# A change to a kernel

A Trainium2 kernel in Tile for eight cores. Each change is traced through the code before it is run; then its result is given, and at the end why.

## The inputs

From the reference program:

~~~python
D_MODEL = 1024
BATCH = 1
SEQ = 1024
DEPTH = 1
HEAD_DIM = 64
CONV_WIDTH = D_MODEL // 2
CONV_K = 3
N_Q_HEADS = (D_MODEL // 2) // HEAD_DIM
N_KV_HEADS = 2
Q_PER_KV = N_Q_HEADS // N_KV_HEADS
ATTN_WIDTH = N_Q_HEADS * HEAD_DIM
KV_WIDTH = N_KV_HEADS * HEAD_DIM
MIX_WIDTH = CONV_WIDTH + ATTN_WIDTH
IN_WIDTH = 3 * CONV_WIDTH + ATTN_WIDTH + 2 * KV_WIDTH
WINDOW = 128
BLOCK = 128
N_BUCKETS = 32
MAX_DISTANCE = 128
N_EXPERTS = 32
TOP_K = 4
D_FF = D_MODEL
SWIGLU_LIMIT = 7.0
SWIGLU_ALPHA = 1.702
MOE_BLOCK = 128
EPS = 1e-5
kernel_name = "hymba_conv_swa_sink_t5_moe_block"
_drawn_inputs = setup_float32
def setup_float32(seed: int = 0) -> dict:
    key = jax.random.key(0)
    ks = jax.random.split(key, 20)
    f32 = jnp.float32
    nrm = lambda k, shape, s: jax.random.normal(k, shape, f32) * s
    return {
        "x": nrm(ks[0], (BATCH, SEQ, D_MODEL), 1.0),
        "norm_mix": 1.0 + nrm(ks[1], (DEPTH, D_MODEL), 0.02),
        "w_in": nrm(ks[2], (DEPTH, D_MODEL, IN_WIDTH), D_MODEL ** -0.5),
        "b_in": nrm(ks[3], (DEPTH, IN_WIDTH), 0.02),
        "conv_w": nrm(ks[4], (DEPTH, CONV_K, CONV_WIDTH), CONV_K ** -0.5),
        "q_norm": 1.0 + nrm(ks[5], (DEPTH, HEAD_DIM), 0.02),
        "k_norm": 1.0 + nrm(ks[6], (DEPTH, HEAD_DIM), 0.02),
        "sinks": nrm(ks[7], (DEPTH, N_Q_HEADS), 1.0),
        "rel_bias": nrm(ks[8], (N_BUCKETS, N_Q_HEADS), 0.1),
        "out_norm_conv": 1.0 + nrm(ks[9], (DEPTH, CONV_WIDTH), 0.02),
        "out_norm_attn": 1.0 + nrm(ks[10], (DEPTH, ATTN_WIDTH), 0.02),
        "w_out": nrm(ks[11], (DEPTH, MIX_WIDTH, D_MODEL), MIX_WIDTH ** -0.5),
        "b_out": nrm(ks[12], (DEPTH, D_MODEL), 0.02),
        "norm_ffn": 1.0 + nrm(ks[13], (DEPTH, D_MODEL), 0.02),
        "w_router": nrm(ks[14], (DEPTH, D_MODEL, N_EXPERTS), D_MODEL ** -0.5),
        "b_router": nrm(ks[15], (DEPTH, N_EXPERTS), 0.01),
        "w1": nrm(ks[16], (DEPTH, N_EXPERTS, D_MODEL, 2 * D_FF), D_MODEL ** -0.5),
        "b1": nrm(ks[17], (DEPTH, N_EXPERTS, 2 * D_FF), 0.02),
        "w2": nrm(ks[18], (DEPTH, N_EXPERTS, D_FF, D_MODEL), D_FF ** -0.5),
        "b2": nrm(ks[19], (DEPTH, N_EXPERTS, D_MODEL), 0.02),
    }
def setup_float32(seed=0):
    import zlib
    import numpy as np
    out = dict(_drawn_inputs(seed))
    spreads = {}
    factors = {'sinks': 5.325, 'b1': 6.852, 'b2': 7.921}
    for name, (base, spread) in spreads.items():
        noise = np.random.default_rng([zlib.crc32(name.encode()), seed]).standard_normal(out[name].shape)
        drawn = base * np.exp(spread * noise) if base else spread * noise
        out[name] = __import__('jax').numpy.asarray(drawn.astype(out[name].dtype))
    for name, factor in factors.items():
        out[name] = (out[name] * factor).astype(out[name].dtype)
    return out
def setup_inputs():
    return {k: jnp.asarray(v).astype(jnp.bfloat16) for k, v in setup_float32(0).items()}
~~~

## The kernel

This version passes the check below.

~~~python
import math
import numpy as np
import concourse.bass as bass
from concourse import mybir
from concourse.kernels.custom_comms.mesh import tile_mesh_einops_device
ALL = ("core_a", "core_b", "hbm")
F32 = mybir.dt.float32
BF16 = mybir.dt.bfloat16
F16 = mybir.dt.float16
I32 = mybir.dt.int32
U32 = mybir.dt.uint32
U16 = mybir.dt.uint16
ALU = mybir.AluOpType
ACTF = mybir.ActivationFunctionType
AX = mybir.AxisListType
P = 128
D = 1024
C = 256
LIMIT = 256
NE = 4
EPS = 1e-5
ALPHA = 1.702
NEG = -1e30
WARM = 8
AHEAD = 3
GROUPS = [list(range(8))]
def input_shard_spec():
    return {
        "w1": (None, ALL, None, None),
        "b1": (None, ALL, None),
        "w2": (None, ALL, None, None),
        "b2": (None, ALL, None),
    }
def _bucket_onehot():
    m = np.arange(384)
    rel = 255 - m
    n = np.maximum(rel, 0)
    nf = np.maximum(n, 1).astype(np.float32)
    large = 16 + (np.log(nf / np.float32(16)) / np.float32(math.log(128 / 16)) * 16).astype(np.int32)
    large = np.minimum(large, 31)
    b = np.where(n < 16, n, large)
    oh = np.zeros((128, 384), np.float32)
    ok = (rel >= 0) & (rel < 128)
    oh[b[ok], m[ok]] = 1.0
    oh[32, m[~ok]] = 1.0
    return oh
class Region:
    def __init__(self, pool, *ranges):
        self.pool, self.free, self.tags = pool, [list(r) for r in ranges], {}
    def take(self, nbytes):
        nbytes = (nbytes + 31) // 32 * 32
        for r in self.free:
            if r[0] + nbytes <= r[1]:
                r[0] += nbytes
                return r[0] - nbytes
        raise AssertionError((nbytes, self.free))
    def tile(self, shape, dtype, name, tag=None, bufs=1):
        nbytes = int(np.prod(shape[1:])) * (4 if dtype in (F32, I32, U32) else 2)
        if tag is None:
            return self.pool.tile(shape, dtype, name=name, offset=self.take(nbytes))
        if tag not in self.tags:
            self.tags[tag] = [0, [self.take(nbytes) for _ in range(bufs)]]
        turns = self.tags[tag]
        turns[0] += 1
        n = turns[0]
        return self.pool.tile(shape, dtype, name=f"{name}_{n}", offset=turns[1][n % len(turns[1])])
def kernel(tc, ins, outs):
    import ml_dtypes
    nc = tc.nc
    out = outs[0]
    V, S, T, G = nc.vector, nc.scalar, nc.tensor, nc.gpsimd
    x2 = ins["x"][0]
    w_in = ins["w_in"][0]
    pid = nc.partition_id()
    def bc(ap, shape):
        return ap.to_broadcast(shape)
    ident = np.eye(128, dtype=np.float32)
    rev = ident[:, ::-1].copy()
    tri = np.triu(np.ones((128, 128), np.float32), 1)
    ones = np.ones((128, 128), np.float32)
    iota_row = np.tile(np.arange(128, dtype=np.float32), (128, 1))
    cb = np.concatenate([ones, ident, tri], axis=1).astype(ml_dtypes.bfloat16)
    ch = np.concatenate([ident, rev, iota_row], axis=1).astype(np.float16)
    t_of = np.arange(128)[:, None]
    cf = np.concatenate([
        (t_of + 128 * np.arange(8)[None, :]).astype(np.float32),
        np.tile(np.array([[0.0, 128.0 if LIMIT > 128 else 1.0]], np.float32), (128, 1)),
        (1024.0 + t_of + np.array([[0.0, 128.0]])).astype(np.float32),
    ], axis=1).astype(np.float32)
    cb_d = nc.inline_tensor(cb, name="const_bf")
    ch_d = nc.inline_tensor(ch, name="const_f16")
    oh_d = nc.inline_tensor(_bucket_onehot()[:33].astype(ml_dtypes.bfloat16), name="const_oh")
    cf_d = nc.inline_tensor(cf, name="const_f32")
    accs = [nc.dram_tensor(f"moe_acc{n}", (1280, 512), BF16) for n in range(2)]
    u_d = nc.dram_tensor("toeplitz", (8, 384), BF16)
    hg_d = nc.dram_tensor("h2_all", (1024, D), F16)
    from contextlib import ExitStack
    ET = mybir.EngineType
    with ExitStack() as es:
        es.enter_context(tc.manual_schedule(engines={ET.SP, ET.PE, ET.DVE, ET.Activation}))
        keep = es.enter_context(tc.sbuf_pool(name="keep", bufs=1))
        wp = es.enter_context(tc.sbuf_pool(name="weights", bufs=1))
        cbt = keep.tile([P, 384], BF16, name="cbt")
        cht = keep.tile([P, 384], F16, name="cht")
        cft = keep.tile([P, 12], F32, name="cft")
        ones_b, ident_b, tri_b = cbt[:, 0:128], cbt[:, 128:256], cbt[:, 256:384]
        ident_h, rev_h, iota_h = cht[:, 0:128], cht[:, 128:256], cht[:, 256:384]
        tok_tb, hi2, dump = cft[:, 0:8], cft[:, 8:10], cft[:, 10:12]
        EXP_BYTES = 49152
        HG_AT = 2 * EXP_BYTES + 53248
        wi = wp.tile([P, 8, 2304], BF16, name="wi", offset=2 * EXP_BYTES)
        wo = wp.tile([P, 8, D], BF16, name="wo", offset=2 * EXP_BYTES + 36864)
        ph = es.enter_context(ExitStack())
        p0 = Region(wp, (32768, 32768 + 4096))
        pa = Region(wp, (32768 + 4096, EXP_BYTES), (EXP_BYTES, 2 * EXP_BYTES), (HG_AT, HG_AT + 16384))
        pp = ph.enter_context(tc.psum_pool(name="psum_a", bufs=2))
        h2 = p0.tile([P, 8, 128], F16, name="h2")
        vr = p0.tile([P, 32], F32, name="vr")
        x_own = pa.tile([P, D], BF16, name="x_own")
        x_halo = pa.tile([P, D], BF16, name="x_halo")
        halo_row = ((pid + 7) % 8) * 128
        rb = pa.tile([33, 8], BF16, name="rb")
        V.memset(rb[:], NEG)
        oh_b = pa.tile([33, 384], BF16, name="oh_b")
        rows3 = pa.tile([1, 3, D], BF16, name="rows3")
        rows = pa.tile([34, P], BF16, name="rows")
        b_in = ins["b_in"]
        b_row = pa.tile([1, 768], BF16, name="b_row")
        sinks = pa.tile([P, 8], BF16, name="sinks")
        wr = pa.tile([P, 8, 32], BF16, name="wr")
        br = pa.tile([1, 32], BF16, name="br")
        b1r = pa.tile([32, 256], BF16, name="b1r")
        b2r = pa.tile([NE * 8, P], BF16, name="b2r")
        wi_v = w_in.rearrange("(p k) c -> p k c", k=8)
        nc.sync.dma_start(out=x_own[:], in_=x2[bass.ds(pid * 128, 128), :])
        nc.sync.dma_start(out=cbt[:], in_=cb_d[:, :])
        nc.sync.dma_start(out=x_halo[:], in_=x2[bass.ds(halo_row, 128), :])
        S.dma_start(out=rows3[:, 0, :], in_=ins["norm_mix"][0:1, :])
        S.dma_start(out=rb[0:32, :], in_=ins["rel_bias"][:, :])
        S.dma_start(out=oh_b[:], in_=oh_d[:, :])
        S.dma_start(out=b_row[:], in_=b_in[0:1, 1536:2304])
        S.dma_start(out=rows3[:, 2, :], in_=ins["b_out"][0:1, :])
        S.dma_start(out=rows3[:, 1, :], in_=ins["norm_ffn"][0:1, :])
        nc.sync.dma_start(out=cht[:], in_=ch_d[:, :])
        for h in range(2):
            nc.sync.dma_start(out=wi[:, 4 * h:4 * h + 4, 1536:2304], in_=wi_v[:, 4 * h:4 * h + 4, 1536:2304])
        for j, key in enumerate(("q_norm", "k_norm")):
            G.dma_start(out=rows[32 + j:33 + j, :].rearrange("o (g d) -> o g d", g=2), in_=ins[key][0:1, :].unsqueeze(1).to_broadcast([1, 2, 64]))
        G.dma_start(out=rows[0:12, :], in_=b_in[0, 0:1536].rearrange("(r c) -> r c", c=128))
        G.dma_start(out=rows[12:24, :], in_=ins["conv_w"][0].rearrange("j (a c) -> (j a) c", c=128))
        G.dma_start(out=rows[24:28, :], in_=ins["out_norm_conv"][0].rearrange("(a c) -> a c", c=128))
        G.dma_start(out=rows[28:32, :], in_=ins["out_norm_attn"][0].rearrange("(a c) -> a c", c=128))
        G.dma_start(out=sinks[:], in_=ins["sinks"][0:1, :].partition_broadcast(128))
        ftab = pa.tile([P, 8, 2], F32, name="ftab")
        V.memset(ftab[:], 0.0)
        V.memset(ftab[:, 1:8, 1:2], 1.0)
        V.memset(ftab[:, 0:1, 0:1], NEG)
        flag = pa.tile([P, 2], F32, name="flag")
        V.tensor_copy(flag[:], ftab[:, bass.ds(pid, 1), :].rearrange("p o c -> p (o c)"))
        negflag, oneflag = flag[:, 0:1], flag[:, 1:2]
        eps = keep.tile([P, 1], F32, name="eps")
        V.memset(eps[:], EPS)
        S.preload_act_table_set("natural_log_exp_and_others")
        def rstd(dst, ss, n):
            S.activation(dst, ss, ACTF.Ln, scale=1.0 / n, bias=eps[0:dst.shape[0], :])
            S.activation(dst, dst, ACTF.Exp, scale=-0.5)
        def spread(i, copy, dst):
            for n in range(2):
                w_ps = pp.tile([P, 512], F32, name="w_ps", tag="w", bufs=4)
                T.matmul(w_ps[:], lhsT=ones_b[0:1, :], rhs=rows3[:, i, 512 * n:512 * n + 512], start=True, stop=True)
                copy(dst[:, 512 * n:512 * n + 512], w_ps[:])
        wz = pa.tile([P, 512], BF16, name="wz")
        V.memset(wz[:], 0.0)
        w_ps0 = pp.tile([P, 512], F32, name="w_ps0", tag="c")
        def warm(n, dst, src):
            for _ in range(n):
                T.matmul(dst, lhsT=src[:, 0:128], rhs=src, start=True, stop=True)
        warm(WARM, w_ps0[:], wz[:])
        ups = pp.tile([8, 384], F32, name="ups", tag="s")
        T.matmul(ups[:], lhsT=rb[:], rhs=oh_b[0:33, :], start=True, stop=True)
        u_sb = pa.tile([8, 384], BF16, name="u_sb")
        V.tensor_copy(u_sb[:], ups[:])
        nc.sync.dma_start(out=u_d[:, :], in_=u_sb[:])
        bias = pa.tile([P, 8, 256], BF16, name="bias")
        nc.sync.dma_start(out=bias[:], in_=bass.AP(u_d, 0, [[1, 128], [384, 8], [1, 256]]))
        nc.sync.dma_start(out=wi[:, 0:4, 0:1536], in_=wi_v[:, 0:4, 0:1536])
        nc.sync.dma_start(out=wi[:, 4:8, 0:1536], in_=wi_v[:, 4:8, 0:1536])
        nc.sync.dma_start(out=wo[:], in_=ins["w_out"][0].rearrange("(a p) c -> p a c", p=128))
        nc.sync.dma_start(out=wr[:], in_=ins["w_router"][0].rearrange("(p k) e -> p k e", k=8))
        nc.sync.dma_start(out=br[:], in_=ins["b_router"][0:1, :])
        nc.sync.dma_start(out=cft[:], in_=cf_d[:, :])
        nc.sync.dma_start(out=b1r[:], in_=ins["b1"][0].rearrange("e (f c) -> (e f) c", c=256))
        nc.sync.dma_start(out=b2r[:], in_=ins["b2"][0].rearrange("e (f c) -> (e f) c", c=128))
        flight = []
        def piece(out, in_):
            d = nc.sync.dma_start(out=out, in_=in_)
            flight.append(d)
            if len(flight) > AHEAD:
                tc.add_manual_dep(d.ins, flight[-1 - AHEAD].ins.name, mybir.DependencyInfo(mybir.DependencyClass.Sync, mybir.DependencyReason.DATA),
                                  reason="weight pieces in flight")
        def load_w1(e):
            off = (e % 3) * EXP_BYTES
            a = wp.tile([P, 8, 2048], BF16, name=f"w1_{e}", offset=off)
            w1v = ins["w1"][0, e].rearrange("(p k) c -> p k c", k=8)
            for h in range(4):
                piece(a[:, 2 * h:2 * h + 2, :], w1v[:, 2 * h:2 * h + 2, :])
            return a
        def load_w2(e):
            b = wp.tile([P, 8, D], BF16, name=f"w2_{e}", offset=(e % 3) * EXP_BYTES + 32768)
            for h in range(2):
                piece(b[:, 4 * h:4 * h + 4, :], ins["w2"][0, e].rearrange("(k p) c -> p k c", p=128)[:, 4 * h:4 * h + 4, :])
            return b
        w1t, w2t = {0: load_w1(0)}, {}
        zt = pa.tile([P, 512], BF16, name="zt")
        V.memset(zt[:], 0.0)
        for acc in accs:
            piece(acc[:, :].rearrange("(r p) d -> p r d", p=128), zt[:].unsqueeze(1).to_broadcast([P, 10, 512]))
        kTz = [pa.tile([P, 2, 128], F16, name=f"kTz{g}") for g in range(2)]
        for g in range(2):
            V.memset(kTz[g][:], 0.0)
        nm_b = pa.tile([P, D], BF16, name="nm_b")
        bout = pa.tile([P, D], BF16, name="bout")
        nf_b = pa.tile([P, D], BF16, name="nf_b")
        hTs = [pa.tile([P, 4, 256], F16, name=f"hT{i}") for i in range(2)]
        hTk = lambda k, lo_, hi_: hTs[k // 4][:, k % 4, lo_:hi_]
        spread(0, V.tensor_copy, nm_b[:])
        spread(2, V.tensor_copy, bout[:])
        rsx = {}
        for blk, xt in ((1, x_own), (0, x_halo)):
            junk = pa.tile([P, D], BF16, name="junk", tag="junk")
            ssx = pa.tile([P, 1], F32, name=f"ssx{blk}")
            rsx[blk] = pa.tile([P, 1], F32, name=f"rsx{blk}")
            S.activation(junk[:], xt[:], ACTF.Square, accum_out=ssx[:])
            rstd(rsx[blk][:], ssx[:], D)
        spread(1, S.copy, nf_b[:])
        def transposed(blk, xt):
            xn = pa.tile([P, 8, 128], F16, name="xn", tag="xn", bufs=2)
            V.scalar_tensor_tensor(xn[:], xt[:].rearrange("p (a k) -> p k a", k=8), rsx[blk][:], nm_b[:].rearrange("p (a k) -> p k a", k=8), ALU.mult, ALU.mult)
            tp = pp.tile([P, 8, 128], F16, name="tp", tag="s")
            for k in range(8):
                T.transpose(tp[:, k, :], xn[:, k, :], ident_h)
            S.copy(hTs[0][:, :, 128 * blk:128 * blk + 128], tp[:, 0:4, :])
            V.tensor_copy(hTs[1][:, :, 128 * blk:128 * blk + 128], tp[:, 4:8, :])
        transposed(1, x_own)
        q_ps = pp.tile([P, 512], F32, name="q_ps", tag="c")
        T.matmul(q_ps[:], lhsT=ones_b[0:1, :], rhs=b_row[:, 0:512], start=True, stop=False)
        for k in range(8):
            T.matmul(q_ps[:], lhsT=hTk(k, 128, 256), rhs=wi[:, k, 1536:2048], start=False, stop=k == 7)
        transposed(0, x_halo)
        kv_ps = pp.tile([P, 2, 256], F32, name="kv_ps", tag="c")
        for blk in (1, 0):
            T.matmul(kv_ps[:, blk, :], lhsT=ones_b[0:1, :], rhs=b_row[:, 512:768], start=True, stop=False)
            for k in range(8):
                T.matmul(kv_ps[:, blk, :], lhsT=hTk(k, 128 * blk, 128 * blk + 128), rhs=wi[:, k, 2048:2304], start=False, stop=k == 7)
        rps = pp.tile([P, 34], BF16, name="rps", tag="s")
        T.transpose(rps[:], rows[:], ident_b[0:34, 0:34])
        chv = pa.tile([P, 34], F32, name="chv")
        x1p = pa.tile([P, D], F32, name="x1p")
        V.tensor_scalar(bias[:, :, 0:128], bias[:, :, 0:128], negflag, None, ALU.add)
        V.tensor_copy(chv[:], rps[:])
        qsq = pa.tile([P, 768], F32, name="qsq")
        ssq = pa.tile([P, 12], F32, name="ssq")
        rsq = pa.tile([P, 12], F32, name="rsq")
        S.activation(qsq[:, 0:512], q_ps[:], ACTF.Square)
        V.tensor_reduce(ssq[:, 0:8], qsq[:, 0:512].rearrange("p (h d) -> p h d", d=64), AX.X, ALU.add)
        rstd(rsq[:, 0:8], ssq[:, 0:8], 64)
        G.tensor_tensor(x1p[:], x_own[:], bout[:], ALU.add)
        S.activation(qsq[:, 512:768].rearrange("p (b c) -> p b c", b=2), kv_ps[:, :, 0:128], ACTF.Square)
        qn = pa.tile([P, 4, 2, 64], F16, name="qn")
        V.tensor_tensor(qn[:].rearrange("p j g d -> p g j d"), q_ps[:].rearrange("p (g j d) -> p g j d", g=2, j=4),
                        bc(rsq[:, 0:8].rearrange("p (g j) -> p g j", g=2).unsqueeze(3), [P, 2, 4, 64]), ALU.mult)
        V.tensor_reduce(ssq[:, 8:12], qsq[:, 512:768].rearrange("p (h d) -> p h d", d=64), AX.X, ALU.add)
        rstd(rsq[:, 8:12], ssq[:, 8:12], 64)
        w_ps1 = pp.tile([P, 512], F32, name="w_ps1", tag="w", bufs=4)
        warm(5, w_ps1[:], wz[:])
        qt_ps = pp.tile([P, 4, 128], F16, name="qt_ps", tag="s")
        for j in range(4):
            T.transpose(qt_ps[:, j, :], qn[:, j, :, :].rearrange("p g d -> p (g d)"), rev_h)
        qT = pa.tile([P, 4, 128], F16, name="qT")
        S.copy(qT[:], qt_ps[:])
        kn = pa.tile([P, 2, 2, 64], F16, name="kn")
        V.tensor_tensor(kn[:], kv_ps[:, :, 0:128].rearrange("p b (g d) -> p b g d", g=2),
                        bc(rsq[:, 8:12].rearrange("p (b g) -> p b g", b=2).unsqueeze(3), [P, 2, 2, 64]), ALU.mult)
        qks = pa.tile([P, 1], F32, name="qks")
        V.scalar_tensor_tensor(qks[:], chv[:, 32:33], 0.125, chv[:, 33:34], ALU.mult, ALU.mult)
        kt_ps = pp.tile([P, 2, 128], F16, name="kt_ps", tag="s")
        for blk in range(2):
            T.transpose(kt_ps[:, blk, :], kn[:, blk, :, :].rearrange("p g d -> p (g d)"), ident_h)
        for g in range(2):
            V.tensor_scalar(kTz[g][64 * g:64 * g + 64, :, :], kt_ps[64 * g:64 * g + 64, :, :], qks[64 * g:64 * g + 64, :], None, ALU.mult)
        vv = pa.tile([P, 2, 128], BF16, name="vv")
        S.copy(vv[:], kv_ps[:, :, 128:256])
        hd = lambda nm, dt=F32, sh=(2,): [pa.tile([P, *sh], dt, name=f"{nm}{i}") for i in range(4)]
        mx, negm, sd, den = hd("mx"), hd("negm"), hd("sd"), hd("den")
        pr, pT = hd("pr", F16, (2, 256)), hd("pT", F16, (4, 128))
        scs = []
        for i in range(4):
            sc = pp.tile([P, 2, 256], F32, name="sc", tag="w", bufs=4)
            g = i // 2
            for j in range(2):
                h = 2 * i + j
                T.matmul(sc[:, j, :], lhsT=ident_b, rhs=bias[:, h, :], start=True, stop=False)
                T.matmul(sc[:, j, :], lhsT=qT[:, h % 4, :], rhs=kTz[g][:].rearrange("p b k -> p (b k)"), start=False, stop=True)
            scs.append(sc)
        ycT = [pa.tile([P, 128], BF16, name=f"ycT{a}") for a in range(4)]
        ysc = [pa.tile([P, 128], BF16, name=f"ysc{a}") for a in range(4)]
        CUTS = ((0, 128, 128), (128, 126, 130), (258, 126, 130))
        def conv_mm(cps, a):
            for s_, (base, lo_, n) in enumerate(CUTS):
                col = 512 * s_ + 128 * a
                for k in range(8):
                    T.matmul(cps[:, base:base + n], lhsT=wi[:, k, col:col + 128], rhs=hTk(k, lo_, 256), start=k == 0, stop=k == 7)
        u1s, cus, yys = ([pa.tile([P, n], F32, name=f"{nm}{a}") for a in range(4)] for nm, n in (("u1", 130), ("cu", 130), ("yy", 128)))
        def conv_u(cps, a):
            S.activation(u1s[a][:], cps[:, 258:388], ACTF.Identity, bias=chv[:, 8 + a:9 + a])
        def conv_cu(cps, a):
            V.scalar_tensor_tensor(cus[a][:], cps[:, 128:258], chv[:, 4 + a:5 + a], u1s[a][:], ALU.add, ALU.mult)
            V.tensor_scalar(cus[a][:, 0:2], cus[a][:, 0:2], oneflag, None, ALU.mult)
        def conv_t0(a):
            S.mul(yys[a][:], cus[a][:, 2:130], chv[:, 20 + a:21 + a])
        def conv_y(cps, a):
            yy, cu = yys[a], cus[a]
            V.scalar_tensor_tensor(yy[:], cu[:, 1:129], chv[:, 16 + a:17 + a], yy[:], ALU.mult, ALU.add)
            V.scalar_tensor_tensor(yy[:], cu[:, 0:128], chv[:, 12 + a:13 + a], yy[:], ALU.mult, ALU.add)
            V.scalar_tensor_tensor(yy[:], cps[:, 0:128], chv[:, a:a + 1], yy[:], ALU.add, ALU.mult)
        def conv_out(a):
            S.mul(ycT[a][:], yys[a][:], chv[:, 24 + a:25 + a])
            S.activation(ysc[a][:], yys[a][:], ACTF.Square)
        for i in range(4):
            V.tensor_reduce(mx[i][:], scs[i][:], AX.X, ALU.max)
            V.tensor_tensor(mx[i][:], mx[i][:], sinks[:, 2 * i:2 * i + 2], ALU.max)
            V.tensor_scalar(negm[i][:], mx[i][:], -1.0, None, ALU.mult)
            V.tensor_tensor(sd[i][:], sinks[:, 2 * i:2 * i + 2], negm[i][:], ALU.add)
            for j in range(2):
                S.activation(pr[i][:, j, :], scs[i][:, j, :], ACTF.Exp, bias=negm[i][:, j:j + 1], accum_out=den[i][:, j:j + 1])
            S.activation(sd[i][:], sd[i][:], ACTF.Exp)
        cps = [pp.tile([P, 512], F32, name="cps", tag="c" if a < 2 else "w", bufs=2 if a < 2 else 4) for a in range(4)]
        for a in range(4):
            conv_mm(cps[a], a)
        for i in range(4):
            V.tensor_tensor(den[i][:], den[i][:], sd[i][:], ALU.add)
            V.reciprocal(den[i][:], den[i][:])
            for j in range(2):
                V.tensor_scalar(pr[i][:, j, :], pr[i][:, j, :], den[i][:, j:j + 1], None, ALU.mult)
        for a in range(2):
            conv_u(cps[a], a)
            conv_cu(cps[a], a)
        for i in range(4):
            pt_ps = pp.tile([P, 4, 128], F16, name="pt_ps", tag="s")
            for j in range(2):
                for blk in range(2):
                    T.transpose(pt_ps[:, 2 * j + blk, :], pr[i][:, j, 128 * blk:128 * blk + 128], rev_h)
            S.copy(pT[i][:], pt_ps[:])
        ya_ps = pp.tile([P, 4, 128], F32, name="ya_ps", tag="s")
        for h in range(8):
            g, o = h // 4, 64 * (h % 2)
            for blk in range(2):
                T.matmul(ya_ps[o:o + 64, h // 2, :], lhsT=vv[:, blk, 64 * g:64 * g + 64], rhs=pT[h // 2][:, 2 * (h % 2) + blk, :], start=blk == 0, stop=blk == 1)
        for a in range(2):
            conv_t0(a)
            conv_y(cps[a], a)
        yaT = pa.tile([P, 4, 128], BF16, name="yaT")
        ysa = pa.tile([P, 4, 128], BF16, name="ysa")
        V.tensor_tensor(yaT[:], ya_ps[:], bc(chv[:, 28:32].unsqueeze(2), [P, 4, 128]), ALU.mult)
        S.activation(ysa[:], ya_ps[:], ACTF.Square)
        conv_out(0)
        conv_out(1)
        for a in range(2, 4):
            conv_u(cps[a], a)
            conv_cu(cps[a], a)
            conv_t0(a)
        for a in range(2, 4):
            conv_y(cps[a], a)
            conv_out(a)
        rca = [pa.tile([P, 1], F32, name=f"rca{i}") for i in range(2)]
        ss2 = [pa.tile([P, 1], F32, name=f"ss2{i}") for i in range(2)]
        x1 = [keep.tile([P, 512], F32, name=f"x1{n}") for n in range(2)]
        for br_ in (1, 0):
            src = [yaT[:, a, :] for a in range(4)] if br_ else [t[:] for t in ycT]
            sq = [ysa[:, a, :] for a in range(4)] if br_ else [t[:] for t in ysc]
            if br_:
                ss_ps = pp.tile([P, 1], F32, name="ss_ps", tag="s")
                for a in range(4):
                    T.matmul(ss_ps[:], lhsT=sq[a], rhs=ones_b[:, 0:1], start=a == 0, stop=a == 3)
            o_ps = []
            for n in range(2):
                o = pp.tile([P, 512], F32, name="o_ps", tag="w" if br_ else "c", bufs=4 if br_ else 2)
                for a in range(4):
                    T.matmul(o[:], lhsT=src[a], rhs=wo[:, 4 * br_ + a, 512 * n:512 * n + 512], start=a == 0, stop=a == 3)
                o_ps.append(o)
            if not br_:
                ss_ps = pp.tile([P, 1], F32, name="ss_ps", tag="s")
                for a in range(4):
                    T.matmul(ss_ps[:], lhsT=sq[a], rhs=ones_b[:, 0:1], start=a == 0, stop=a == 3)
            rstd(rca[br_][:], ss_ps[:], 512)
            for n in range(2):
                half = slice(512 * n, 512 * n + 512)
                V.scalar_tensor_tensor(x1[n][:], o_ps[n][:], rca[br_][:], x1p[:, half] if br_ else x1[n][:], ALU.mult, ALU.add)
                if br_ == 0:
                    junk = pa.tile([P, D], BF16, name="junk", tag="junk")
                    S.activation(junk[:, 0:512], x1[n][:], ACTF.Square, accum_out=ss2[n][:])
        xw = [pa.tile([P, 8, 64], F32, name=f"xw{n}") for n in range(2)]
        rs2 = pa.tile([P, 1], F32, name="rs2")
        for n in range(2):
            V.tensor_tensor(xw[n][:], x1[n][:].rearrange("p (a k) -> p k a", k=8), nf_b[:, 512 * n:512 * n + 512].rearrange("p (a k) -> p k a", k=8), ALU.mult)
            if n == 0:
                V.tensor_tensor(ss2[0][:], ss2[0][:], ss2[1][:], ALU.add)
        rstd(rs2[:], ss2[0][:], D)
        S.mul(h2[:, :, 0:64], xw[0][:], rs2[:])
        V.tensor_scalar(h2[:, :, 64:128], xw[1][:], rs2[:], None, ALU.mult)
        tp2 = pp.tile([P, 8, 128], F16, name="tp2", tag="s")
        for k in range(8):
            T.transpose(tp2[:, k, :], h2[:, k, :], ident_h)
        h2T = [pa.tile([P, 4, 128], F16, name=f"h2T{i}") for i in range(2)]
        S.copy(h2T[0][:], tp2[:, 0:4, :])
        V.tensor_copy(h2T[1][:], tp2[:, 4:8, :])
        r_ps = pp.tile([P, 32], F32, name="r_ps", tag="s")
        T.matmul(r_ps[:], lhsT=ones_b[0:1, :], rhs=br[:], start=True, stop=False)
        for k in range(8):
            T.matmul(r_ps[:], lhsT=h2T[k // 4][:, k % 4, :], rhs=wr[:, k, :], start=False, stop=k == 7)
        m8 = pa.tile([P, 8], F32, name="m8")
        rl = pa.tile([P, 32], F32, name="rl")
        V.tensor_copy(rl[:], r_ps[:])
        V.max(m8[:], rl[:])
        nm0 = pa.tile([P, 1], F32, name="nm0")
        V.tensor_scalar(nm0[:], m8[:, 0:1], -1.0, None, ALU.mult)
        ex = pa.tile([P, 32], F32, name="ex")
        S.activation(ex[:], rl[:], ACTF.Exp, bias=nm0[:])
        S.preload_act_table_set("silu_and_others")
        exs = pa.tile([P, 1], F32, name="exs")
        msk = pa.tile([P, 32], F32, name="msk")
        V.tensor_scalar(msk[:], rl[:], m8[:, 3:4], None, ALU.is_ge)
        V.tensor_tensor(ex[:], ex[:], msk[:], ALU.mult)
        V.tensor_reduce(exs[:], ex[:], AX.X, ALU.add)
        V.reciprocal(exs[:], exs[:])
        V.scalar_tensor_tensor(vr[:], ex[:], exs[:], msk[:], ALU.mult, ALU.add)
        V.tensor_tensor(vr[:], vr[:], msk[:], ALU.add)
        vg = keep.tile([P, 8, 32], F32, name="vg")
        tile_mesh_einops_device(tc, vg[:], vr[:], repeat="R p f -> S p R f", replica_groups=GROUPS, stream="route")
        tile_mesh_einops_device(tc, hg_d[:, :], h2[:].rearrange("p k a -> p (k a)"), repeat="R p f -> S (R p) f", replica_groups=GROUPS, stream="rows")
        b1ps = pp.tile([P, 2, 32], BF16, name="b1ps", tag="s")
        for two in range(2):
            T.transpose(b1ps[:, two, :], b1r[:].rearrange("r (c two) -> r two c", two=2)[:, two, :], ident_b[0:32, 0:32])
        b2ps = pp.tile([P, 32], BF16, name="b2ps", tag="s")
        T.transpose(b2ps[:], b2r[:], ident_b[0:32, 0:32])
        b2t = keep.tile([P, 32], F32, name="b2t")
        V.tensor_copy(b2t[:], b2ps[:])
        b1g = keep.tile([P, 32], F32, name="b1g")
        V.tensor_copy(b1g[:], b1ps[:, 0, :])
        b1l = keep.tile([P, 32], F32, name="b1l")
        V.tensor_scalar(b1l[:], b1ps[:, 1, :], 7.0, 1.0 / ALPHA, ALU.add, ALU.mult)
        ph.close()
        mb = es.enter_context(tc.sbuf_pool(name="moe", bufs=1))
        mp = es.enter_context(tc.psum_pool(name="psum_m", bufs=1))
        hps = [mp.tile([P, 2, C], F32, name=f"hp{i}") for i in range(3)]
        yps = [mp.tile([P, 512], F32, name=f"yp{i}") for i in range(3)]
        gls = [mb.tile([P, C], F16, name=f"gl{i}") for i in range(2)]
        sls = [mb.tile([P, C], F16, name=f"sl{i}") for i in range(2)]
        lis = [mb.tile([P, C], F16, name=f"li{i}") for i in range(2)]
        for t in gls + sls + lis:
            G.memset(t[:], 0.0)
        for t in hps:
            V.memset(t[:], 0.0)
        r2 = Region(wp, (2 * EXP_BYTES, 3 * EXP_BYTES))
        vm = r2.tile([P, NE, 8], F32, name="vm")
        V.tensor_copy(vm[:].rearrange("p e b -> p b e"), vg[:, :, bass.ds(pid * NE, NE)])
        mk = r2.tile([P, 10, NE], BF16, name="mk")
        V.memset(mk[:], 0.0)
        V.tensor_scalar(mk[:, 1:9, :].rearrange("p b e -> p e b"), vm[:], 1.0, None, ALU.is_ge)
        ps = yps[0][:, 0:36].rearrange("p (b e) -> p b e", e=NE)
        T.matmul(ps.rearrange("p b e -> p (b e)"), lhsT=tri_b, rhs=mk[:, 1:10, :].rearrange("p b e -> p (b e)"), start=True, stop=False)
        for s_ in range(8, 0, -1):
            lo_ = s_ if s_ > 1 else 0
            T.matmul(ps[:, lo_:9, :].rearrange("p b e -> p (b e)"), lhsT=ones_b, rhs=mk[:, lo_ - s_ + 1:10 - s_, :].rearrange("p b e -> p (b e)"), start=False, stop=s_ == 1)
        mkf = r2.tile([P, NE, 8], F32, name="mkf")
        V.tensor_scalar(mkf[:], vm[:], 1.0, None, ALU.is_ge)
        pos = r2.tile([P, NE, 8], F32, name="pos")
        V.tensor_scalar(pos[:], mkf[:], -8192.0, 8192.0, ALU.mult, ALU.add)
        gt = r2.tile([P, NE, 8], F32, name="gt")
        V.scalar_tensor_tensor(gt[:], mkf[:], -2.0, vm[:], ALU.mult, ALU.add)
        posi = r2.tile([P, NE, 8], I32, name="posi")
        V.tensor_tensor(posi[:], pos[:], ps[:, 0:8, :].rearrange("p b e -> p e b"), ALU.add)
        loi = r2.tile([P, NE, 8], I32, name="loi")
        V.tensor_scalar(loi[:], posi[:], 127, None, ALU.bitwise_and)
        lo = r2.tile([P, NE, 8], F16, name="lo")
        V.tensor_copy(lo[:], loi[:])
        A128 = r2.tile([P, NE, 8, 128], F16, name="A128")
        onehot = lambda e: V.tensor_tensor(A128[:, e, :, :], bc(lo[:, e, :].unsqueeze(2), [P, 8, 128]), bc(iota_h.unsqueeze(1), [P, 8, 128]), ALU.is_equal)
        hi = r2.tile([P, NE, 8], I32, name="hi")
        V.tensor_scalar(hi[:], posi[:], 0x3F80, None, ALU.bitwise_and)
        oh2 = r2.tile([P, NE, 8, 2], F32, name="oh2")
        V.tensor_tensor(oh2[:], bc(hi[:].unsqueeze(3), [P, NE, 8, 2]), bc(hi2.unsqueeze(1).unsqueeze(1), [P, NE, 8, 2]), ALU.is_equal)
        tks = r2.tile([P, NE, 8], F32, name="tks")
        V.scalar_tensor_tensor(tks[:], bc(tok_tb.unsqueeze(1), [P, NE, 8]), -1024.0, posi[:], ALU.add, ALU.subtract)
        Bs = r2.tile([P, NE, 8, 2, 2], F16, name="Bs")
        V.tensor_tensor(Bs[:, :, :, 0, :], oh2[:], bc(tks[:].unsqueeze(3), [P, NE, 8, 2]), ALU.mult)
        V.tensor_tensor(Bs[:, :, :, 1, :], oh2[:], bc(gt[:].unsqueeze(3), [P, NE, 8, 2]), ALU.mult)
        onehot(0)
        cnt = mb.tile([1, NE], I32, name="cnt")
        over = mb.tile([1, NE + 1], I32, name="over")
        sidx = mb.tile([P, NE, 2], U32, name="sidx")
        gidx0 = wp.tile([P, 2], U32, name="gidx0", offset=32768)
        gidx = mb.tile([P, NE, 2], U32, name="gidx")
        sgate = mb.tile([P, NE, 2], F32, name="sgate")
        xg = {}
        reg_t, reg_v, reg_s = {}, {}, {}
        def width(E, i):
            r = E.value_load(cnt[0:1, i:i + 1], min_val=1, max_val=C)
            reg = E.shape_register(i)
            E.move_shape([reg], [[(1, r)]])
            return reg
        xTs = {}
        def bring(e):
            xT = [wp.tile([P, 4, C], BF16, name=f"xT{e}_{i}", offset=HG_AT + 4096 * e + 2048 * i) for i in range(2)]
            for s_ in range(2):
                tp3 = mp.tile([P, 8, 128], F16, name="tp3", tag="t", bufs=2)
                for k in range(8):
                    T.transpose(tp3[:, k, :], xg[e, s_][:, 128 * k:128 * k + 128], ident_h)
                S.copy(xT[0][:, :, 128 * s_:128 * s_ + 128], tp3[:, 0:4, :])
                V.tensor_copy(xT[1][:, :, 128 * s_:128 * s_ + 128], tp3[:, 4:8, :])
            xTs[e] = xT
        def slots(e):
            if e:
                onehot(e)
            si_ps = yps[1 + e % 2][:, 0:4]
            for b in range(8):
                T.matmul(si_ps, lhsT=A128[:, e, b, :], rhs=Bs[:, e, b, :, :].rearrange("p v h -> p (v h)"), start=b == 0, stop=b == 7)
            if e == 0:
                V.tensor_scalar(cnt[:, 0:NE], ps[0:1, 8, :], 1.0, float(C), ALU.max, ALU.min)
                V.tensor_scalar(over[:, 0:NE], ps[0:1, 8, :], 127.0 - LIMIT, 0.0, ALU.add, ALU.max)
                V.tensor_scalar(over[:, 0:NE], over[:, 0:NE], 7, None, ALU.arith_shift_right)
                V.tensor_reduce(over[:, NE:NE + 1], over[:, 0:NE], AX.X, ALU.max)
            sf = r2.tile([P, 2], F32, name="sf", tag="sf", bufs=2)
            gi = gidx0[:] if e == 0 else gidx[:, e, :]
            V.tensor_tensor(sf[:], si_ps[:, 0:2], dump, ALU.add)
            V.tensor_scalar(gi, sf[:], 1023.0, None, ALU.min)
            V.tensor_copy(sidx[:, e, :], sf[:])
            V.tensor_copy(sgate[:, e, :], si_ps[:, 2:4])
            for s_ in range(2):
                t = mb.tile([P, D], F16, name="xg", tag="xg", bufs=6)
                G.indirect_dma_start(out=t[:], out_offset=None, in_=hg_d[:, :],
                                     in_offset=bass.IndirectOffsetOnAxis(ap=gi[:, s_:s_ + 1], axis=0))
                xg[e, s_] = t
            if e == 0:
                w2t[0] = load_w2(0)
                w1t[1] = load_w1(1)
            if e == 0:
                fb = {nm: r2.tile(sh, dt, name="fb_" + nm) for nm, sh, dt in (
                    ("shift", [P, 1], F32), ("p", [P, 8], F32), ("ph", [P, 8], F16), ("A", [P, 8, 128], F16), ("tk", [P, 8], F32), ("B", [P, 8, 2], F16),
                    ("sf", [P, 1], F32), ("si", [P, 1], U32), ("gi", [P, 1], U32), ("gate", [P, 1], F32), ("xg", [P, D], F16), ("xT", [P, 8, 128], BF16),
                    ("w", [P, 8, 512], BF16), ("act", [P, 8, 128], F16), ("gl", [P, 128], F16), ("sl", [P, 128], F16), ("li", [P, 128], F16), ("y", [P, 512], BF16), ("yT", [P, 128], BF16))}
                tpf = mp.tile([P, 8, 128], F16, name="tpf", tag="t", bufs=2)
                tpb = mp.tile([P, 8, 128], BF16, name="tpb", tag="t", bufs=2)
                with tc.If(nc.values_load(over[0:1, NE:NE + 1], min_val=0, max_val=8) > 0):
                    for e2 in range(NE):
                        V.memset(fb["shift"][:], float(LIMIT))
                        with tc.For_i(0, nc.values_load(over[0:1, e2:e2 + 1], min_val=0, max_val=8)):
                            V.tensor_scalar(fb["p"][:], posi[:, e2, :], fb["shift"][:], None, ALU.subtract)
                            V.tensor_copy(fb["ph"][:], fb["p"][:])
                            V.tensor_tensor(fb["A"][:], bc(fb["ph"][:].unsqueeze(2), [P, 8, 128]), bc(iota_h.unsqueeze(1), [P, 8, 128]), ALU.is_equal)
                            V.scalar_tensor_tensor(fb["tk"][:], tok_tb, -1024.0, fb["p"][:], ALU.add, ALU.subtract)
                            V.tensor_copy(fb["B"][:, :, 0], fb["tk"][:])
                            V.tensor_copy(fb["B"][:, :, 1], gt[:, e2, :])
                            sp = yps[1][:, 0:2]
                            for b in range(8):
                                T.matmul(sp, lhsT=fb["A"][:, b, :], rhs=fb["B"][:, b, :], start=b == 0, stop=b == 7)
                            V.tensor_tensor(fb["sf"][:], sp[:, 0:1], dump[:, 0:1], ALU.add)
                            V.tensor_copy(fb["si"][:], fb["sf"][:])
                            V.tensor_scalar(fb["gi"][:], fb["sf"][:], 1023.0, None, ALU.min)
                            V.tensor_copy(fb["gate"][:], sp[:, 1:2])
                            V.tensor_scalar(fb["shift"][:], fb["shift"][:], 128.0, None, ALU.add)
                            G.indirect_dma_start(out=fb["xg"][:], out_offset=None, in_=hg_d[:, :], in_offset=bass.IndirectOffsetOnAxis(ap=fb["gi"][:, 0:1], axis=0))
                            for k in range(8):
                                T.transpose(tpf[:, k, :], fb["xg"][:, 128 * k:128 * k + 128], ident_h)
                            V.tensor_copy(fb["xT"][:], tpf[:])
                            for q in range(4):
                                nc.sync.dma_start(out=fb["w"][:], in_=ins["w1"][0, e2].rearrange("(p k) c -> p k c", k=8)[:, :, 512 * q:512 * q + 512])
                                wg = fb["w"][:].rearrange("p k (f c two) -> p k f two c", two=2, c=128)
                                for f in range(2):
                                    col = 8 * e2 + 2 * q + f
                                    for two in range(2):
                                        for k in range(8):
                                            T.matmul(hps[0][:, two, 0:128], lhsT=wg[:, k, f, two, :], rhs=fb["xT"][:, k, :], start=k == 0, stop=k == 7)
                                    V.tensor_scalar(fb["gl"][:], hps[0][:, 0, 0:128], b1g[:, col:col + 1], 7.0, ALU.add, ALU.min)
                                    S.activation(fb["li"][:], hps[0][:, 1, 0:128], ACTF.Relu, scale=1.0 / ALPHA, bias=b1l[:, col:col + 1])
                                    S.activation(fb["sl"][:], fb["gl"][:], ACTF.Silu, scale=ALPHA)
                                    V.tensor_scalar(fb["li"][:], fb["li"][:], 14.0 / ALPHA, -6.0 / ALPHA, ALU.min, ALU.add)
                                    V.tensor_tensor(fb["act"][:, 2 * q + f, :], fb["li"][:], fb["sl"][:], ALU.mult)
                            for n in range(2):
                                nc.sync.dma_start(out=fb["w"][:], in_=ins["w2"][0, e2].rearrange("(k p) c -> p k c", p=128)[:, :, 512 * n:512 * n + 512])
                                for db in range(4):
                                    for f in range(8):
                                        T.matmul(yps[0][:, 0:128], lhsT=fb["w"][:, f, 128 * db:128 * db + 128], rhs=fb["act"][:, f, :], start=f == 0, stop=f == 7)
                                    col = 8 * e2 + 4 * n + db
                                    V.tensor_scalar(fb["yT"][:], yps[0][:, 0:128], b2t[:, col:col + 1], None, ALU.add)
                                    T.transpose(tpb[:, db, :], fb["yT"][:], ident_b)
                                V.tensor_scalar(fb["y"][:], tpb[:, 0:4, :].rearrange("p a d -> p (a d)"), fb["gate"][:], None, ALU.mult)
                                G.indirect_dma_start(out=accs[n][:, :], out_offset=bass.IndirectOffsetOnAxis(ap=fb["si"][:, 0:1], axis=0),
                                                     in_=fb["y"][:], in_offset=None, compute_op=ALU.add)
            reg_t[e], reg_s[e] = width(T, e), width(S, e)
            reg_v[e] = width(V, e)
        slots(0)
        slots(1)
        warm(4, hps[2][:].rearrange("p t c -> p (t c)"), w1t[0][:, 0, 0:512])
        bring(0)
        w2t[1] = load_w2(1)
        scat = {}
        acts = [mb.tile([P, 8, C], BF16, name=f"act{i}") for i in range(2)]
        yTs = [mb.tile([P, 8, C], BF16, name="yT")]
        for t in acts + yTs:
            G.memset(t[:], 0.0)
        def w2_blocks(e, dbs):
            for f in range(8):
                for db in dbs:
                    T.matmul(yps[db % 3][:, 0:C].shape_from_register(reg_t[e]), lhsT=w2t[e][:, f, 128 * db:128 * db + 128],
                             rhs=acts[e % 2][:, f, :].shape_from_register(reg_t[e]), start=f == 0, stop=f == 7)
            for db in dbs:
                o, yp, col = yTs[0][:, db, :], yps[db % 3][:, 0:C], b2t[:, 8 * e + db:8 * e + db + 1]
                if db % 2:
                    V.tensor_scalar(o.shape_from_register(reg_v[e]), yp.shape_from_register(reg_v[e]), col, None, ALU.add)
                else:
                    S.activation(o.shape_from_register(reg_s[e]), yp.shape_from_register(reg_s[e]), ACTF.Identity, bias=col)
        def w2_rows(e, s_, n):
            tpy = mp.tile([P, 4, 128], BF16, name="tpy", tag="t", bufs=2)
            for db in range(4):
                T.transpose(tpy[:, db, :], yTs[0][:, 4 * n + db, 128 * s_:128 * s_ + 128], ident_b)
            yt = mb.tile([P, 512], BF16, name="yt", tag="yt", bufs=8)
            src = tpy[:].rearrange("p a d -> p (a d)")
            if s_ == 0:
                S.mul(yt[:], src, sgate[:, e, s_:s_ + 1])
            else:
                V.tensor_scalar(yt[:], src, sgate[:, e, s_:s_ + 1], None, ALU.mult)
            g = G.indirect_dma_start(out=accs[n][:, :], out_offset=bass.IndirectOffsetOnAxis(ap=sidx[:, e, s_:s_ + 1], axis=0),
                                     in_=yt[:], in_offset=None, compute_op=ALU.add)
            if s_:
                tc.declare_no_dep(g.ins, scat[e, n, 0].ins, reason="slot tiles of one expert hold different tokens and dump rows")
            scat[e, n, s_] = g
        def w1_block(e, f):
            w1g = w1t[e][:].rearrange("p k (f c two) -> p k f two c", two=2, c=128)
            i = 8 * e + f
            hp, gl, sl, li, col = hps[i % 3], gls[i % 2], sls[i % 2], lis[i % 2], i
            for two in range(2):
                for k in range(8):
                    T.matmul(hp[:, two, :].shape_from_register(reg_t[e]), lhsT=w1g[:, k, f, two, :],
                             rhs=xTs[e][k // 4][:, k % 4, :].shape_from_register(reg_t[e]), start=k == 0, stop=k == 7)
            V.tensor_scalar(gl[:].shape_from_register(reg_v[e]), hp[:, 0, :].shape_from_register(reg_v[e]), b1g[:, col:col + 1], 7.0, ALU.add, ALU.min)
            S.activation(li[:].shape_from_register(reg_s[e]), hp[:, 1, :].shape_from_register(reg_s[e]), ACTF.Relu, scale=1.0 / ALPHA, bias=b1l[:, col:col + 1])
            S.activation(sl[:].shape_from_register(reg_s[e]), gl[:].shape_from_register(reg_s[e]), ACTF.Silu, scale=ALPHA)
            V.tensor_scalar(li[:], li[:], 14.0 / ALPHA, -6.0 / ALPHA, ALU.min, ALU.add)
            V.tensor_tensor(acts[e % 2][:, f, :], li[:], sl[:], ALU.mult)
        LEAD = 2
        for e in range(NE):
            if e == 1:
                w1t[3] = load_w1(3)
                w2t[3] = load_w2(3)
            for f in range(LEAD if e else 0, 8):
                w1_block(e, f)
                if e and f - LEAD < 2:
                    w2_rows(e - 1, 0, f - LEAD)
                    w2_rows(e - 1, 1, f - LEAD)
                if e == 0 and f < 2:
                    slots(2 + f)
                if e == 0 and f == 1:
                    w1t[2] = load_w1(2)
                    w2t[2] = load_w2(2)
                if f == 5 and e < NE - 1:
                    bring(e + 1)
            if e < NE - 1:
                for f in range(LEAD):
                    w1_block(e + 1, f)
            w2_blocks(e, (0, 1, 2))
            w2_blocks(e, (3, 4, 5))
            if e == NE - 1:
                w2_rows(e, 0, 0)
                w2_rows(e, 1, 0)
            w2_blocks(e, (6, 7))
        w2_rows(NE - 1, 0, 1)
        w2_rows(NE - 1, 1, 1)
        b1w = w2t[NE - 1][:, 0, 0:512]
        R1 = EXP_BYTES
        rcs, ogs = [], []
        for n in range(2):
            rc = wp.tile([P, 8, 512], BF16, name=f"rc{n}", offset=R1 + 8192 * n)
            tile_mesh_einops_device(tc, rc[:], accs[n][0:1024, :], rearrange="R (S t) d -> S t R d", replica_groups=GROUPS, stream=f"sum{n}")
            rcs.append(rc)
        for n in range(2):
            zp = yps[n]
            warm(16 if n == 0 else 10, hps[0][:].rearrange("p t c -> p (t c)"), b1w)
            for r in range(8):
                T.matmul(zp[:], lhsT=ident_b, rhs=rcs[n][:, r, :], start=r == 0, stop=r == 7)
            oo = wp.tile([P, 512], BF16, name=f"oo{n}", offset=R1 + 16384 + 1024 * n)
            V.tensor_tensor(oo[:], zp[:], x1[n][:], ALU.add)
            og = wp.tile([P, 8, 512], BF16, name=f"og{n}", offset=R1 + 18432 + 8192 * n)
            tile_mesh_einops_device(tc, og[:], oo[:], repeat="R p f -> S p R f", replica_groups=GROUPS, stream=f"out{n}")
            nc.sync.dma_start(out=out[0].rearrange("(r p) d -> p r d", p=128)[:, :, 512 * n:512 * n + 512], in_=og[:])
~~~

## The check

Each version is built for the chip and then run in the instruction-level simulator with its race detector on. The run must end, and the outputs must be finite and agree with the reference within bounds. A version can fail by a data race, a semaphore race, a deadlock, NaN or inf, wrong values, a read of memory that it has not written, or a refusal by the build. The simulator fills memory that was never written with NaN and refuses most reads of bytes that still belong to an earlier tile. Tile gives a tile its slot at its first write; tiles of one tag take their slots in the order in which the code first writes them, while other ready work may be reordered; a deadlock over slots is found when the kernel is built.

## Change 1, to the kernel above

~~~diff
--- before.py
+++ after.py
@@ -206,9 +206,10 @@
                 piece(a[:, 2 * h:2 * h + 2, :], w1v[:, 2 * h:2 * h + 2, :])
             return a
         def load_w2(e):
-            b = wp.tile([P, 8, D], BF16, name=f"w2_{e}", offset=(e % 3) * EXP_BYTES + 32768)
-            for h in range(2):
-                piece(b[:, 4 * h:4 * h + 4, :], ins["w2"][0, e].rearrange("(k p) c -> p k c", p=128)[:, 4 * h:4 * h + 4, :])
+            return [load_w2h(e, h) for h in range(2)]
+        def load_w2h(e, h):
+            b = wp.tile([P, 4, D], BF16, name=f"w2_{e}_{h}", offset=(e % 3) * EXP_BYTES + 32768 + 8192 * h)
+            piece(b[:], ins["w2"][0, e].rearrange("(k p) c -> p k c", p=128)[:, 4 * h:4 * h + 4, :])
             return b
         w1t, w2t = {0: load_w1(0)}, {}
         zt = pa.tile([P, 512], BF16, name="zt")
@@ -450,6 +451,7 @@
         b1l = keep.tile([P, 32], F32, name="b1l")
         V.tensor_scalar(b1l[:], b1ps[:, 1, :], 7.0, 1.0 / ALPHA, ALU.add, ALU.mult)
         ph.close()
+        w2t[0] = [load_w2h(0, 0)]
         mb = es.enter_context(tc.sbuf_pool(name="moe", bufs=1))
         mp = es.enter_context(tc.psum_pool(name="psum_m", bufs=1))
         hps = [mp.tile([P, 2, C], F32, name=f"hp{i}") for i in range(3)]
@@ -485,7 +487,7 @@
         lo = r2.tile([P, NE, 8], F16, name="lo")
         V.tensor_copy(lo[:], loi[:])
         A128 = r2.tile([P, NE, 8, 128], F16, name="A128")
-        onehot = lambda e: V.tensor_tensor(A128[:, e, :, :], bc(lo[:, e, :].unsqueeze(2), [P, 8, 128]), bc(iota_h.unsqueeze(1), [P, 8, 128]), ALU.is_equal)
+        onehot = lambda E, e: E.tensor_tensor(A128[:, e, :, :], bc(lo[:, e, :].unsqueeze(2), [P, 8, 128]), bc(iota_h.unsqueeze(1), [P, 8, 128]), ALU.is_equal)
         hi = r2.tile([P, NE, 8], I32, name="hi")
         V.tensor_scalar(hi[:], posi[:], 0x3F80, None, ALU.bitwise_and)
         oh2 = r2.tile([P, NE, 8, 2], F32, name="oh2")
@@ -495,11 +497,11 @@
         Bs = r2.tile([P, NE, 8, 2, 2], F16, name="Bs")
         V.tensor_tensor(Bs[:, :, :, 0, :], oh2[:], bc(tks[:].unsqueeze(3), [P, NE, 8, 2]), ALU.mult)
         V.tensor_tensor(Bs[:, :, :, 1, :], oh2[:], bc(gt[:].unsqueeze(3), [P, NE, 8, 2]), ALU.mult)
-        onehot(0)
+        onehot(V, 0)
         cnt = mb.tile([1, NE], I32, name="cnt")
         over = mb.tile([1, NE + 1], I32, name="over")
         sidx = mb.tile([P, NE, 2], U32, name="sidx")
-        gidx0 = wp.tile([P, 2], U32, name="gidx0", offset=32768)
+        gidx0 = wp.tile([P, 2], U32, name="gidx0", offset=32768 + 8192)
         gidx = mb.tile([P, NE, 2], U32, name="gidx")
         sgate = mb.tile([P, NE, 2], F32, name="sgate")
         xg = {}
@@ -520,8 +522,8 @@
                 V.tensor_copy(xT[1][:, :, 128 * s_:128 * s_ + 128], tp3[:, 4:8, :])
             xTs[e] = xT
         def slots(e):
-            if e:
-                onehot(e)
+            if e == 1:
+                onehot(V, e)
             si_ps = yps[1 + e % 2][:, 0:4]
             for b in range(8):
                 T.matmul(si_ps, lhsT=A128[:, e, b, :], rhs=Bs[:, e, b, :, :].rearrange("p v h -> p (v h)"), start=b == 0, stop=b == 7)
@@ -542,9 +544,10 @@
                                      in_offset=bass.IndirectOffsetOnAxis(ap=gi[:, s_:s_ + 1], axis=0))
                 xg[e, s_] = t
             if e == 0:
-                w2t[0] = load_w2(0)
+                w2t[0].append(load_w2h(0, 1))
                 w1t[1] = load_w1(1)
-            if e == 0:
+                for j in (2, 3):
+                    onehot(G, j)
                 fb = {nm: r2.tile(sh, dt, name="fb_" + nm) for nm, sh, dt in (
                     ("shift", [P, 1], F32), ("p", [P, 8], F32), ("ph", [P, 8], F16), ("A", [P, 8, 128], F16), ("tk", [P, 8], F32), ("B", [P, 8, 2], F16),
                     ("sf", [P, 1], F32), ("si", [P, 1], U32), ("gi", [P, 1], U32), ("gate", [P, 1], F32), ("xg", [P, D], F16), ("xT", [P, 8, 128], BF16),
@@ -601,9 +604,12 @@
             reg_v[e] = width(V, e)
         slots(0)
         slots(1)
-        warm(4, hps[2][:].rearrange("p t c -> p (t c)"), w1t[0][:, 0, 0:512])
         bring(0)
+        slots(2)
+        slots(3)
         w2t[1] = load_w2(1)
+        w1t[2] = load_w1(2)
+        w2t[2] = load_w2(2)
         scat = {}
         acts = [mb.tile([P, 8, C], BF16, name=f"act{i}") for i in range(2)]
         yTs = [mb.tile([P, 8, C], BF16, name="yT")]
@@ -612,7 +618,7 @@
         def w2_blocks(e, dbs):
             for f in range(8):
                 for db in dbs:
-                    T.matmul(yps[db % 3][:, 0:C].shape_from_register(reg_t[e]), lhsT=w2t[e][:, f, 128 * db:128 * db + 128],
+                    T.matmul(yps[db % 3][:, 0:C].shape_from_register(reg_t[e]), lhsT=w2t[e][f // 4][:, f % 4, 128 * db:128 * db + 128],
                              rhs=acts[e % 2][:, f, :].shape_from_register(reg_t[e]), start=f == 0, stop=f == 7)
             for db in dbs:
                 o, yp, col = yTs[0][:, db, :], yps[db % 3][:, 0:C], b2t[:, 8 * e + db:8 * e + db + 1]
@@ -658,11 +664,6 @@
                 if e and f - LEAD < 2:
                     w2_rows(e - 1, 0, f - LEAD)
                     w2_rows(e - 1, 1, f - LEAD)
-                if e == 0 and f < 2:
-                    slots(2 + f)
-                if e == 0 and f == 1:
-                    w1t[2] = load_w1(2)
-                    w2t[2] = load_w2(2)
                 if f == 5 and e < NE - 1:
                     bring(e + 1)
             if e < NE - 1:
@@ -676,16 +677,16 @@
             w2_blocks(e, (6, 7))
         w2_rows(NE - 1, 0, 1)
         w2_rows(NE - 1, 1, 1)
-        b1w = w2t[NE - 1][:, 0, 0:512]
+        b1w = w2t[NE - 1][0][:, 0, 0:512]
         R1 = EXP_BYTES
         rcs, ogs = [], []
         for n in range(2):
             rc = wp.tile([P, 8, 512], BF16, name=f"rc{n}", offset=R1 + 8192 * n)
             tile_mesh_einops_device(tc, rc[:], accs[n][0:1024, :], rearrange="R (S t) d -> S t R d", replica_groups=GROUPS, stream=f"sum{n}")
             rcs.append(rc)
+        warm(WARM, hps[0][:].rearrange("p t c -> p (t c)"), b1w)
         for n in range(2):
             zp = yps[n]
-            warm(16 if n == 0 else 10, hps[0][:].rearrange("p t c -> p (t c)"), b1w)
             for r in range(8):
                 T.matmul(zp[:], lhsT=ident_b, rhs=rcs[n][:, r, :], start=r == 0, stop=r == 7)
             oo = wp.tile([P, 512], BF16, name=f"oo{n}", offset=R1 + 16384 + 1024 * n)
~~~

### Trace

1. The diff in order:
   - `load_w2` becomes two tiles `w2_{e}_{h}` of [P,4,1024] BF16, 8192 bytes each, at slot + 32768 + 8192*h.
   - After `ph.close()`, `w2t[0] = [load_w2h(0, 0)]`, bytes 32768..40960.
   - `onehot` takes an engine. Experts 0 and 1 use V; 2 and 3 use G, inside `slots(0)`.
   - `gidx0` moves from 32768 to 40960.
   - `slots(0)` appends half 1 and drops the second `if e == 0`.
   - `warm(4, hps[2]...)` is removed. `slots(2)`, `slots(3)`, `load_w1(2)` and `load_w2(2)` move ahead of the expert loop.
   - `w2_blocks` indexes `w2t[e][f // 4][:, f % 4, ...]`; `b1w` reads half 0.
   - The final warms of 16 and 10 become one `warm(WARM, ...)` of 8 into `hps[0]`.

2. Indices of the halves. The source slice `4 * h:4 * h + 4` puts k-chunk f in half f//4, row f%4. f=0 gives (0,0), f=3 gives (0,3), f=4 gives (1,0), f=7 gives (1,3). Column slices of 128 up to db=7 end at 1024. `w2t[0]` is a one-element list, appended to in `slots(0)`, so its length is 2 before `w2_blocks(0, ...)`. The others come as two-element lists from `load_w2`. `load_w2h` is defined before the first call. Each byte of the old tile is covered once.

3. Does the early half-0 DMA overwrite live bytes? 32768..40960 holds `h2` (8*128*2 = 2048 bytes, 32768..34816), `vr` (128 bytes after it), `x_own` (36864..38912) and `x_halo` (38912..40960). `x_halo` is last read by `transposed(0, ...)`, and `x_own` by the `x1p` add on G. `h2` and `vr` are read by the transposes and by the two `tile_mesh_einops_device` calls, all earlier in the code. The new tile's first write therefore depends on release of those tiles, and release depends on every accessor, the sends included. The old `gidx0` at 32768 was also written over `h2` with only the route data behind it, so that same release edge was already needed. The new DMA waits; it does not race.

4. Could that wait close a cycle? The SP queue follows code order. Half 0 waits for this core's sends of `h2`. Behind it on SP stand half 1 and `w1_1`, on which no send in the two streams depends. The mesh calls are traced before half 0, so what they put on SP precedes it. Their internals are left out. The piece chain: `w1_0` is pieces 0-3, the two accumulator clears are 4 and 5, half 0 is 6 and waits for 3, half 1 is 7 and waits for 4. Every edge points backward, so no loop appears.

5. `gidx0` at 40960. The first free byte after `x_halo` is 40960, where `rb` sits (16 bytes rounded to 32). `rb` is last read by the `ups` matmul. Half 0 ends exactly at 40960, so the 8 bytes of `gidx0` miss it. Half 1 covers 40960..49152, and its call stands after both gathers that read `gi`; later experts use `gidx`. The overwrite waits for the gathers.

6. One-hots on G. `lo`, `iota_h` and `A128` are F16 in SBUF, so no PSUM operand reaches GpSimd, which the Trainium skill forbids. The operation is an elementwise two-input comparison along each partition. `lo` is written by V before `onehot(V, 0)`. Each call fills its own 2048 bytes per partition of `A128`, and the readers are matmuls on PE. The skill's warning about Pool instructions reading what another Q7 core wrote is not met: the inputs come from V and a DMA, and the output goes to PE. The skill also describes a shared port lock between GpSimd and VectorE, which costs time, not values.

7. Are `A128[:, 2]` and `A128[:, 3]` written before being read? `if e == 1` makes V write row 1. `slots(0)` traces G for rows 2 and 3, before `slots(2)` and `slots(3)`. Row 0 comes from V. All four have a tracked writer.

8. Gather slots. Tag `xg` has 6 buffers. `slots(0)` and `slots(1)` take 1-4, `bring(0)` reads 1 and 2, `slots(2)` takes 5 and 6, and `slots(3)` needs 1 and 2 again. Their last readers, the `bring(0)` transposes, are earlier on PE and, of the `xg` gathers, wait only for 1 and 2. `bring(1)` at f=5 still finds 3 and 4. No slot deadlock.

9. PSUM in the moved calls. `slots(2)` uses `yps[1]`, `slots(3)` uses `yps[2]`; V's reads of the earlier `si_ps` order their reuse. `ps` in `yps[0]` is read only up to `slots(0)`. `cnt` is filled for all experts there, so `width` for 2 and 3 has its value.

10. `load_w1(2)` writes 98304..131072 and `load_w2(2)` 131072..147456, over the `r2` tiles. Is any `r2` tile used afterwards? `A128`, `Bs` and `sf` end with `slots(3)`, and `fb`, `posi` and `gt` belong to `slots(0)`. Both calls follow `slots(3)`; the release edges hold the DMAs. `xT` starts at 151552, above.

11. Removed warms. `hps[2]` still gets `V.memset`, and block f=2 starts with `start=True` at the same register width that its readers use. Nothing reads the warm results. At the end `b1w` lies in `w2_3_0` at 32768, below R1 = 49152, and is still held. `og1` ends at 49152+18432+16384 = 83968, over `w2_1_0`, whose readers ended in expert 1.

12. Slot 0 reuse: `load_w1(3)` and `load_w2(3)` at e=1 come after `w2_blocks(0, ...)` and overwrite 0..49152 only behind expert 0's reads of those bytes.

13. No fault is established. The riskiest access is the early half-0 DMA over `h2` while the rows stream may still be sending. The line closing it is `tile_mesh_einops_device(tc, hg_d[:, :], h2[:]...)`, traced ahead of the load so that release of `h2` includes it. The forecast is a pass, with some remaining doubt about the unprinted mesh code.

Verdict before the run: it passes the check (chance of passing: 86 in 100).

### Result

The version was refused by the build.

~~~text
AssertionError: tensor_tensor on nc.gpsimd: is_equal with in0 dt.float16, in1 dt.float16 and out dt.float16 has no Pool-engine datapath: with a floating-point out the Pool engine runs only pow, or add, subtract and mult on floating-point inputs (neuron-cc: NCC_IBIR766 "the Pool engine only supports pow/add/subtract/mult for float TensorTensor", or NCC_IXCG966 / NCC_IXCG083 when in0 is a 32- or 64-bit integer); use nc.vector.tensor_tensor
~~~

## Trying a fix

The build refuses a `tensor_tensor` on `nc.gpsimd` with `is_equal`, `in0`, `in1` and `out` all `dt.float16`: with a floating-point output the Pool engine runs only pow, add, subtract and mult. The new lambda passes its engine through as `E.tensor_tensor(...)`. `lo`, `iota_h` and `A128` are F16, and `onehot(G, j)` in `slots(0)`, for j = 2 and 3, is the only call that names G. That line sets the refusal off; step 6 checked PSUM, core order and ports but not the operation. A repair can supply rows 2 and 3 of `A128` from an engine that has this comparison as a `tensor_tensor`. V already runs it for rows 0 and 1, so only the engine of this call changes; its early place stays. The other printed Pool `tensor_tensor`, for `x1p`, is an add on floating-point inputs.

~~~diff
--- before.py
+++ after.py
@@ -548,5 +548,5 @@
                 w1t[1] = load_w1(1)
                 for j in (2, 3):
-                    onehot(G, j)
+                    onehot(V, j)
                 fb = {nm: r2.tile(sh, dt, name="fb_" + nm) for nm, sh, dt in (
                     ("shift", [P, 1], F32), ("p", [P, 8], F32), ("ph", [P, 8], F16), ("A", [P, 8, 128], F16), ("tk", [P, 8], F32), ("B", [P, 8, 2], F16),
~~~

All four one-hot calls now use the form that the passing kernel built on VectorE. Rows 2 and 3 are written after `lo` and before the matmuls of `slots(2)` and `slots(3)`; no tile or byte is added. V gains two earlier instructions that wait for nothing later. The refusal may have hidden a fault in the early half-0 load over `h2` or the moved loads; their printed dependencies point backward, so only the unprinted mesh code leaves doubt. Chance of passing: 88 in 100.

The patched version passed the check.

The run confirms that with rows 2 and 3 of `A128` made on V the build accepts the kernel and the check passes; the patched version was not run on a chip. The patch cures the fault. It gives up the move of these two comparisons to Pool and keeps the rest of the change.

## Why change 1 failed

The rule that decides the case comes from the build's message: what Pool may run in a `tensor_tensor` depends on the ALU operation together with the dtypes, and a comparison with a floating-point output is outside that set. Before the change `onehot` had `V.tensor_tensor` written into it, so no caller could choose Pool. The new parameter `E` removed that protection.

On a chip. The build refuses this version, so no program exists and nothing reaches a chip.

The trace in hindsight. Step 6 went wrong. It recorded the F16 operands in SBUF, then closed on the absence of PSUM, on which engines write the inputs and read the output, and on the port lock. It called the operation "an elementwise two-input comparison along each partition" and took for granted that Pool can run it.

The code gave a reason to stop: before the change the only `tensor_tensor` on `G` was the `x1p` addition, while every `ALU.is_equal` ran on `V`. In the Trainium skill, the engine table of "Trainium Architecture — The Big Picture" lists "compare" in the row of VectorE only. That is a hint; the exact rule rests on the message.

Step 7 repeats the error by accepting G as writer of rows 2 and 3. Step 13 finds no fault and forecasts a pass because step 6 had let the call through. The early half-0 load, which step 13 held to be the riskiest access, stays in the patched version, and the check reported nothing against it.

To carry over. When a `tensor_tensor` moves from the Vector engine to Pool, check the ALU operation together with the input and output dtypes: by the message, a floating-point output allows only pow, or add, subtract and mult on floating-point inputs, so a comparison is refused.
